# A change to a kernel

A Trainium2 kernel in Tile. Each change is traced through the code before it is run; then its result is given, and at the end why.

## The inputs

From the reference program:

~~~python
D_MODEL = 1024
BATCH = 1
SEQ = 256
DEPTH = 2
GRID_W = 64
CTX_LEN = 256
N_MIXERS = 3
CHUNK = 64
EPS = 1e-6
ALPHA = (2 * DEPTH) ** 0.25
BETA = (8 * DEPTH) ** -0.25
M_INNER = 2 * D_MODEL
M_HEADS = 4
M_DV = M_INNER // M_HEADS
M_DQK = M_DV // 2
M_CONV = 3
A_HEADS = 8
A_QLORA = 384
A_KVLORA = 256
A_DNOPE = 128
A_DROPE = 64
A_DV = 128
ROPE_BASE = 10000.0
Q_BLOCK = 128
G_HEADS = 4
G_DK = D_MODEL // (2 * G_HEADS)
G_DV = D_MODEL // G_HEADS
G_RANK = 16
G_TAU = 16.0
FFN_DIM = 2816
FFN_CONV = 3
kernel_name = "hybrid_mlstm_mla_gla_convffn_trunk"
~~~

The reference program's inputs, by name, type and shape:

~~~text
x: float32 [1, 256, 1024]
c: float32 [1, 1024]
ctx: float32 [1, 256, 1024]
c_ctx: float32 [1024]
ada_w: float32 [2, 1024, 6144]
ada_b: float32 [2, 6144]
ln_g: float32 [2, 2, 1024]
ln_b: float32 [2, 2, 1024]
ffn_w_in: float32 [2, 1024, 5632]
ffn_conv_w: float32 [2, 3, 2816]
ffn_conv_b: float32 [2, 2816]
ffn_w_out: float32 [2, 2816, 1024]
m_w_up: float32 [1, 1024, 2048]
m_conv_w: float32 [1, 3, 2048]
m_conv_b: float32 [1, 2048]
m_w_qk: float32 [1, 2048, 2048]
m_w_v: float32 [1, 2048, 2048]
m_w_gates: float32 [1, 2, 2048, 8]
m_b_gates: float32 [1, 2, 8]
m_w_og: float32 [1, 1024, 2048]
m_norm_g: float32 [1, 2048]
m_w_out: float32 [1, 2048, 1024]
a_w_dq: float32 [1, 1024, 384]
a_q_norm: float32 [1, 384]
a_w_uq: float32 [1, 384, 1536]
a_w_dkv: float32 [1, 1024, 320]
a_kv_norm: float32 [1, 256]
a_w_ukv: float32 [1, 256, 2048]
a_w_out: float32 [1, 1024, 1024]
g_w_qk: float32 [0, 1024, 1024]
g_w_v: float32 [0, 1024, 1024]
g_w_r: float32 [0, 1024, 1024]
g_w_a1: float32 [0, 2, 1024, 16]
g_w_a2: float32 [0, 2, 16, 512]
g_b_a: float32 [0, 2, 512]
g_norm_g: float32 [0, 1024]
g_w_out: float32 [0, 1024, 1024]
~~~

## The kernel

This version passes the check below. Parts that the changes do not touch are left out, as marked.

~~~python
import numpy as np
from contextlib import ExitStack
import concourse.bass as bass
import concourse.tile as tile
from concourse import mybir
F32 = mybir.dt.float32
F32R = mybir.dt.float32r
I32 = mybir.dt.int32
AF = mybir.ActivationFunctionType
ALU = mybir.AluOpType
AX = mybir.AxisListType
D = 1024
SEQ = 256
CTX = 256
T = SEQ + CTX
DEPTH = 2
GRID_W = 64
EPS = 1e-6
ALPHA = float((2 * DEPTH) ** 0.25)
F = 2816
NF = F // 128
H0 = 4
H1 = 8
DN, DR, DV = 128, 64, 128
ROPE_BASE = 10000.0
NEG = -1e30
CW = 1024
NB, NRAW, NU, NS = 3, 3, 31, 15
SUMS = 5
AHEAD = 8
QA, QB, QC = 2, 4, 6
PA, PB, PC = 0, 2, 4
VE = {1: (3, 0), 2: (3, 0), 3: (3, 0)}
ADA_U, ADA_T, ADA_Q, ADA_M, ADA_F = 1.4, 1.3, 1.6, 0.6, 1.25
NUP = 5
GROUPS = ((0, 2), (2, 4), (4, 6), (6, 8))
LOADS = [(c[0], int(c[1])) for c in "a0 r0 r1 x0 r2 a1 r3 r4 x1 a2 x2 x3 a3".split()]
STEPS = [(c[0], int(c[1])) for c in (
    "S0 W0 A0 D3 T0 D6 M0 W1 W2 S1 00 01 W3 W4 A1 03 T1 M1 02 04 10 11 S2 A2 12 T2 M2 13 14 21 "
    "S3 20 A3 24 T3 22 23 M3 31 32 33 34 30").split()]
TAIL = {"mout": 4, "aout": 7, "fout1": 6}
WIDE = {"mout": 5, "aout": 7, "fout1": 10}
YTAIL = 3
def _stat(w, m, kt0, nkt):
    k = w.shape[0] // 128
    a = w.reshape(k, 128, w.shape[1])[kt0:kt0 + nkt, :, m * 128:(m + 1) * 128]
    return a.transpose(1, 0, 2).reshape(128, nkt * 128)
def _mov(w, kt0, nkt):
    k = w.shape[0] // 128
    return w.reshape(k, 128, w.shape[1])[kt0:kt0 + nkt].transpose(1, 0, 2).reshape(128, -1)
def _plan():
    ids, order = {}, []
    def add(key, cols, wide=False):
        if key not in ids:
            ids[key] = (len(ids), cols)
        order.append((key, wide))
    for m in range(16):
        add(("up", m, 0), 1024)
    for s in range(4):
        for c in range(4):
# ... lines 61 to 68 left out
    add(("gates", 0, 0), 256)
    for h in range(H0):
        for j in range(4):
            for c in range(2):
                add(("qk", (h * 2 + j) if j < 2 else (8 + h * 2 + j - 2), c), 1024)
    for g in range(2):
        for k in range(16):
            add(("mout", 0, k), 1024, g == 1 and k >= 16 - WIDE["mout"])
    for p in range(NF):
        add(("fin0", p, 0), 1024)
# ... lines 79 to 83 left out
    for n in ("y21", "y22", "yt4"):
        for j in range(6):
            if (n, j) == ("yt4", 6 - YTAIL):
                for c, m in enumerate((3, 3, 2)):
                    add(("dkv", 0, c), m * 320)
            add((n, 0, j), cols[j], n == "yt4" and j >= 6 - YTAIL)
    for c in range(2):
        add(("ukn", 0, c), 1024, True)
    for c in range(2):
        add(("uv", 0, c), 1024, True)
    for c in range(4):
        add(("dq", 0, c), 768)
    for c, n in enumerate((2, 1)):
        add(("uqr", 0, c), n * 512)
    for c in range(3):
# ... lines 99 to 107 left out
def _pack(i):
    ids, _ = _plan()
    ws = np.zeros((len(ids), 128, CW), np.float32)
    gz = np.concatenate([i["m_w_gates"][0, 0], i["m_w_gates"][0, 1]], axis=1)
    ukv = i["a_w_ukv"][0].reshape(256, H1, DN + DV)
    uq = i["a_w_uq"][0].reshape(384, H1, DN + DR)
    ukn = np.ascontiguousarray(ukv[:, :, :DN]).reshape(256, H1 * DN)
    uv = np.ascontiguousarray(ukv[:, :, DN:]).reshape(256, H1 * DV)
    uqn = np.ascontiguousarray(uq[:, :, :DN]).reshape(384, H1 * DN)
    uqr = np.ascontiguousarray(uq[:, :, DN:]).reshape(384, H1 * DR)
    qn_blocks = np.concatenate([_stat(uqn, h, 0, 3) for h in range(H1)], axis=1)
    kn_blocks = np.concatenate([_stat(ukn, h, 0, 2) for h in range(H1)], axis=1)
    dkv_s = (0, 3, 6)
    for key, (n, cols) in ids.items():
        kind, a, c = key
        if kind == "up":
            b = _stat(i["m_w_up"][0], a, 0, 8)
        elif kind == "og":
            b = _mov(i["m_w_og"][0][:, a * 512:(a + 1) * 512], 2 * c, 2)
        elif kind == "gates":
            b = gz.reshape(16, 128, 16).transpose(1, 0, 2).reshape(128, 256)
        elif kind[0] in "vy":
            x, y = {"11": (0, 0), "t1": (0, 1), "21": (1, 0), "t4": (1, 0)}.get(kind[1:], (1, 1))
            q = (i["m_w_v"] if kind[0] == "v" else i["ffn_w_out"])[0][:, (2 * a + y) * 512:(2 * a + y + 1) * 512]
            b = np.concatenate([q[k * 128:(k + 1) * 128] for k in (4 * c + x, 4 * c + 2 + x)[:cols // 512]], axis=1)
        elif kind == "qk":
            b = _stat(i["m_w_qk"][0], a, 8 * c, 8)
        elif kind == "mout":
            b = _mov(i["m_w_out"][0], c, 1)
        elif kind in ("fin0", "fin1"):
            b = _stat(i["ffn_w_in"][int(kind[-1])], a + NF * c, 0, 8)
        elif kind in ("fout0", "fout1"):
            b = _mov(i["ffn_w_out"][int(kind[-1])], c, 1)
        elif kind == "dkv":
            b = _mov(i["a_w_dkv"][0], dkv_s[c], cols // 320)
        elif kind == "dq":
            b = _mov(i["a_w_dq"][0], 2 * c, 2)
        elif kind == "ukn":
            b = kn_blocks[:, c * 1024:(c + 1) * 1024]
        elif kind == "uv":
            b = _mov(uv, c, 1)
        elif kind == "uqn":
            b = qn_blocks[:, c * 1024:(c + 1) * 1024]
        elif kind == "uqr":
            b = _mov(uqr, 2 * c, cols // 512)
        elif kind == "aout":
            b = _mov(i["a_w_out"][0], c, 1)
        ws[n, :, :cols] = b
    def col(a):
        a = np.asarray(a)
        k = a.shape[-1] // 128
        a = a.reshape(a.shape[:-1] + (k, 128))
        return np.moveaxis(a, -1, 0).reshape(128, -1)
    bg = np.zeros((128, 1), np.float32)
    for z in range(2):
        bg[32 * z:32 * z + 4, 0] = i["m_b_gates"][0, z, :4]
        bg[64 + 32 * z:64 + 32 * z + 4, 0] = i["m_b_gates"][0, z, 4:]
    parts = {
        "cond": np.stack([col(i["c"][0]), col(i["c_ctx"])], -1).reshape(128, 16),
        "ln_g": col(i["ln_g"]), "ln_b": col(i["ln_b"]),
# ... lines 168 to 180 left out
    rows = SEQ // GRID_W
    row = np.repeat(np.arange(rows, dtype=np.float32), GRID_W)
    cl = np.tile(np.arange(GRID_W, dtype=np.float32), rows)
    nf = DR // 4
# ... lines 185 to 189 left out
    rope = np.stack([np.tile(cc, (1, H1)), np.tile(ss, (1, H1))], 0).astype(np.float32)
# ... lines 191 to 202 left out
class Stream:
    def __init__(self, k, ids, order, ws):
        self.k, self.ids, self.order, self.ws = k, ids, order, ws
        self.n = len(order)
# ... lines 207 to 212 left out
        self.bufs = [(0, [("raw", NRAW)] * NRAW)]
# ... lines 214 to 219 left out
    def ring(self, j):
        return [x for x in self.bufs if x[0] <= j][-1]
    def skip(self, n):
        self.nl = self.ns = self.nu = n
    def _room(self):
        if self.nl >= self.n:
            return False
        j0, ring = self.ring(self.nl)
        tag = ring[(self.nl - j0) % len(ring)][0]
        return [self.tags[j] for j in self.raw].count(tag) < [x[0] for x in ring].count(tag)
    def _load(self):
# ... lines 231 to 234 left out
        tag, bufs = ring[(j - j0) % len(ring)]
        t = k.pool.tile([128, CW], F32, tag=tag, name="raw", bufs=bufs)
# ... lines 237 to 239 left out
        elif key[0] not in ("vt2", "yt2"):
# ... lines 241 to 244 left out
    def _sum(self, j):
        key = self.order[j][0]
        if key[0] in ("vt1", "yt1"):
            nc, pin = self.k.nc, self.k.tc.keep_in_program_order
            t2, b11, b22, b12 = [self.raw[i][:, :self.ids[key][1]] for i in range(j - 3, j + 1)]
            pin(nc.vector.tensor_add(b22, b22, b12))
            pin(nc.vector.tensor_add(t2, b22, b11))
            pin(nc.vector.tensor_add(b12, b12, b11))
    def _split(self):
# ... lines 254 to 259 left out
        while self.nsum < min(j + SUMS, self.n):
# ... lines 261 to 263 left out
            self.nsum += 1
        raw = self.raw.pop(j)
        if wide:
            h, l = [k.pool.tile([128, CW], F32R, tag="u", name="wu", bufs=NU) for _ in range(2)]
        else:
            w = k.pool.tile([128, 2, CW], F32R, tag="w", name="w", bufs=NB)
# ... lines 270 to 272 left out
        if key[0] == "gates":
            v = h[:, 0:512].rearrange("p (k x n) -> p k x n", x=2, n=16)
            src = src.rearrange("p (k n) -> p k n", n=16)
            k.nc.scalar.copy(v[:, :, 0], src)
            k.nc.vector.tensor_sub(v[:, :, 1], src, v[:, :, 0])
        else:
            k.nc.scalar.copy(h[:, :cols], src)
            if key[0] in ("vt2", "yt2"):
                k.nc.scalar.dma_start(k.t2d[key[0][0], key[1], key[2]][:, :cols], src)
# ... lines 282 to 286 left out
    def use(self, key, hold=False):
        i = self.nu
        assert self.order[i][0] == key, (self.order[i], key)
        self.live = [j for j in self.live if j >= i or j in self.kept]
        while self.ns < self.n and self.ns < min(i + AHEAD, self.limit) and (self.order[self.ns][1] or len(self.live) < NB):
            self._split()
        self.nu += 1
        if hold:
            self.kept.append(i)
        r = self.hl.pop(i)
        self.last = r[0]
        return r
    def pump(self, limit):
        self.limit = min(limit, self.n)
        while self.ns < self.limit and (self.order[self.ns][1] or len(self.live) < NB):
            self._split()
    def unhold(self, key=None):
        self.kept = [i for i in self.kept if key is not None and self.order[i][0][0] != key]
class K:
    def __init__(self, tc, es, off, a):
        self.tc, self.nc, self.off, self.a = tc, tc.nc, off, a
        self.pool = es.enter_context(tc.tile_pool(name="sb", bufs=1))
        self.psp = es.enter_context(tc.tile_pool(name="ps", bufs=8, space=bass.MemoryType.PSUM))
        self.dr = es.enter_context(tc.tile_pool(name="dr", bufs=1, space=bass.MemoryType.DRAM))
        self.bg, self.bg2, self.acc2, self.late = [], [], 0, []
    def u(self, name="u", dt=F32R):
        return self.pool.tile([128, 2, 512], dt, tag="u", name=name, bufs=NU)
    def uf(self, name="uf"):
        return self.pool.tile([128, 1024], F32, tag="u", name=name, bufs=NU)
    def s2(self, name="s2"):
        return self.pool.tile([128, 512], F32, tag="s2", name=name, bufs=NS)
    def hf(self, name="hf"):
        return self.pool.tile([128, 2, 256], F32R, tag="s2", name=name, bufs=NS)
    def ps(self, name="ps"):
        return self.psp.tile([128, 512], F32, tag="ps", name=name)
    def tiny(self, n, name):
        return self.pool.tile([128, n], F32, tag="tiny%d" % n, name=name, bufs=6 if n < 8 else 4 if n < 16 else 2)
    def mm3(self, out, w, x, start, stop, on=False):
        mm = self.nc.tensor.matmul
        mm(out, w[0], x[0], start=start, stop=False, skip_group_check=on)
        mm(out, w[0], x[1], start=False, stop=False, skip_group_check=on)
        mm(out, w[1], x[0], start=False, stop=stop, skip_group_check=on)
    def split(self, hi, lo, src):
        self.nc.scalar.copy(hi, src)
        self.nc.vector.tensor_sub(lo, src, hi)
    def smc(self, name):
        o, n = self.off[name]
        return self.sm[:, o:o + n]
    def step(self, q):
        if q:
            try:
                next(q[0])
            except StopIteration:
                q.pop(0)
    def tick(self, n=1, n2=0):
        for _ in range(n):
            self.step(self.bg)
        self.acc2 += n2
        while self.acc2 >= 1:
            self.step(self.bg2)
            self.acc2 -= 1
    def take_late(self):
        self.bg, self.late = self.bg + self.late, []
    def drain(self):
        while self.bg:
            self.step(self.bg)
    def setup(self):
        nc, p = self.nc, self.pool
        a = self.a
        self.sm = p.tile([128, a["sm"].shape[1]], F32, name="sm")
# ... lines 357 to 359 left out
        jp = p.tile([128, 128], I32, tag="s2", name="jp", bufs=NS)
        nc.gpsimd.iota(jp, pattern=[[1, 128]], base=0, channel_multiplier=-1)
        self.ident = p.tile([128, 128], F32, name="ident")
        nc.vector.tensor_scalar(self.ident, jp, 0.0, None, op0=ALU.is_equal)
        self.mask = p.tile([128, 2, 128], F32, name="mask")
        nc.vector.tensor_scalar(self.mask[:, 0], jp, 0.0, NEG, op0=ALU.is_gt, op1=ALU.mult)
        nc.vector.tensor_scalar(self.mask[:, 1], jp, 0.0, NEG, op0=ALU.is_lt, op1=ALU.mult)
        self.k1 = p.tile([128, 1], F32, name="k1")
        nc.vector.memset(self.k1, 1.0)
        self.zero = p.tile([128, 512], F32R, tag="s2", name="zero", bufs=NS)
        nc.vector.memset(self.zero.bitcast(F32), 0.0)
        self.keps = p.tile([128, 1], F32, name="keps")
        nc.vector.memset(self.keps, EPS)
        self.cond = p.tile([128, 8, 2], F32, name="cond")
        nc.scalar.activation(self.cond.rearrange("p a b -> p (a b)"), self.smc("cond"), AF.Silu)
        self.condr = p.tile([128, 8, 4], F32R, name="condr")
        self.split(self.condr[:, :, 0:2], self.condr[:, :, 2:4], self.cond)
        self.mod0 = p.tile([128, 2, 8, 2], F32, name="mod0")
        self.modc = {(0, c): self.mod0[:, c] for c in range(2)}
        self.gd = {}
        self.adav = p.tile([128, 32], F32, name="adav")
        nc.vector.memset(self.adav, 0.0)
        for l in range(2):
            for c in (3, 4) if l == 0 else (0, 1, 3, 4):
                self.modc[l, c] = p.tile([128, 8, 2], F32, name="mod%d%d" % (l, c))
            for c in (2, 5):
                self.gd[l, c] = self.dr.tile([2, D], F32, name="gd%d%d" % (l, c))
    def ada_split(self, g):
        r = []
        ws = self.adaw.pop(g)
        for w in ws:
            hi, lo = [self.pool.tile([128, 1024], F32R, tag="u", name="adas", bufs=NU) for _ in range(2)]
            n = 512 if g == 0 and w is ws[-1] else 1024
            for i in range(0, 1024, n):
                self.split(hi[:, i:i + n], lo[:, i:i + n], w[:, i:i + n])
            r.append((hi, lo))
        return r
    def ada_rows(self, g, parts):
        nc = self.nc
        f0, f1 = GROUPS[g]
        nf = f1 - f0
        n = 256 * nf
        pr = self.ps("adar")
        for i, (hi, lo) in enumerate(parts):
            for kk in range(1024 // n):
                k = i * (1024 // n) + kk
                c = slice(kk * n, (kk + 1) * n)
                for x in (hi, lo):
                    nc.tensor.matmul(pr[0:4, :n], self.condr[:, k, :], x[:, c], start=k == 0 and x is hi,
                                     stop=k == 7 and x is lo)
        r = self.s2("adarow")
        nc.scalar.copy(r[0:4, :n], pr[0:4, :n])
        return r
    def ada_T(self, g, r):
        nf = GROUPS[g][1] - GROUPS[g][0]
        pt = self.ps("adat")
        for i in range(2 * nf):
            self.nc.tensor.transpose(pt[:, 4 * i:4 * i + 4], r[0:4, i * 128:(i + 1) * 128], self.ident[0:4, 0:4])
        return pt
    def ada_cols(self, g, pt):
        nc = self.nc
        f0, f1 = GROUPS[g]
        nf = f1 - f0
        t = self.tiny(8, "adt")[:, 0:4 * nf].rearrange("p (c f b) -> p c f b", c=2, b=2)
        p = pt[:, 0:8 * nf].rearrange("p (c f b) -> p c f b", c=2, b=4)
        b = self.smc("ada_b").rearrange("p (c f) -> p c f", c=2)[:, :, f0:f1].unsqueeze(3).to_broadcast([128, 2, nf, 2])
        nc.vector.tensor_tensor(t, p[:, :, :, 2:4], b, op=ALU.add)
        nc.vector.tensor_tensor(self.mod0[:, :, f0:f1, :], p[:, :, :, 0:2], t, op=ALU.add)
    def ada_bg(self, l, c, k0, k1, nconds):
        nc = self.nc
        if c in (2, 5):
            v = self.adav
            col = v[:, 0:8 * nconds].rearrange("p (j k) -> p k j", k=8)
        else:
            col = self.modc[l, c][:, :, 0:nconds]
        for k in range(k0, k1):
            w = self.art.pop(0)
            self.ar_load()
            for j in range(nconds):
                o = self.pool.tile([128, 1024], F32, tag="junk", name="junk", bufs=1)
                self.gate(col[0:1, k, j:j + 1])
                nc.vector.scalar_tensor_tensor(o, w, 1.0, self.bc[j], op0=ALU.mult, op1=ALU.mult,
                                               accum_out=col[:, k, j:j + 1])
                yield
        b = self.smc("ada_c")[:, 48 * l + 8 * c + k0:48 * l + 8 * c + k1].unsqueeze(2).to_broadcast([128, k1 - k0, nconds])
        col = col[:, k0:k1]
        nc.vector.scalar_tensor_tensor(col, col, 1.0 if c in (1, 4) else 0.0, b, op0=ALU.add, op1=ALU.add)
        if c in (2, 5):
            t = self.pool.tile([128, 32], F32, tag="adat", name="adat", bufs=1)
            nc.vector.transpose(t, v)
            for q in range(4):
                nc.sync.dma_start(self.gd[l, c].rearrange("j (k q i) -> q (j k) i", q=4, i=32)[q, 0:8 * nconds],
                                  t[32 * q:32 * q + 8 * nconds])
    def gate(self, ap):
        self.nc.scalar.copy(ap, self.st.last[0:1, 0:1].bitcast(F32))
    def ar_load(self):
        if self.arq:
            l, c, k = self.arq.pop(0)
            w = self.pool.tile([128, 1024], F32, tag=("ar", "ar", "ar1")[self.nar % 3], name="ar", bufs=(2, 2, 1)[self.nar % 3])
            self.nar += 1
            self.nc.sync.dma_start(w, self.a["adaT"][l, c, k])
            self.art.append(w)
    def ada_all(self, items):
        nc = self.nc
        self.bc = []
        for j in range(2):
            r = self.pool.tile([128, 1024], F32, tag="acc", name="bc", bufs=2)
# ... lines 467 to 469 left out
        self.arq = [(l, c, k) for l, c, k0, k1 in items for k in range(k0, k1)]
        self.art, self.nar = [], 0
        for _ in range(2):
            self.ar_load()
        for _ in range(2):
            yield
        for r in self.bc:
            nc.scalar.activation(r, r, AF.Silu)
        yield
        for l, c, k0, k1 in items:
            yield from self.ada_bg(l, c, k0, k1, 2 if l == 0 or c < 2 else 1)
        self.bc = None
    def mod_tiles(self, ks):
        nc = self.nc
        sh, sc = self.modc[0, 0], self.modc[0, 1]
        for k in ks:
            x = self.xT[k]
            for g in range(2):
                c = 1 - g
                v = x[:, g * 256:(g + 1) * 256]
                if g == 0:
                    nc.vector.tensor_scalar(v, v, sc[:, k, c:c + 1], sh[:, k, c:c + 1], op0=ALU.mult, op1=ALU.add)
                else:
                    nc.scalar.activation(v, v, AF.Identity, bias=sh[:, k, c:c + 1], scale=sc[:, k, c:c + 1])
            if k == 0:
                self.h_split(k)
        for k in ks:
            if k > 0:
                self.h_split(k)
    def h_split(self, k):
        h = self.u("hT")
        self.split(h[:, 0, :], h[:, 1, :], self.xT[k])
        self.hT.append(h)
    def start_up(self):
        nc, st = self.nc, self.st
        self.hT = []
        self.xcd = self.dr.tile([16, 128, 512], F32, name="xcd")
        self.xmd = self.dr.tile([16, 128, 512], F32, name="xmd")
        self.t2d = {(n, p, j): self.dr.tile([128, 1024], F32, name="t2d")
                    for n, a, b in (("v", 2, 4), ("y", 1, 6)) for p in range(a) for j in range(b)}
        self.xA, self.x1, self.xc, self.xcr = {}, {}, [], []
        w, ps, raws = [], [], []
        src = self.a["ada_w"][0]
        self.adaw, self.xT = {}, []
        for op, g in LOADS:
            f0, f1 = GROUPS[g] if op != "r" else (0, 0)
            if op == "a":
                wd = 128 * (f1 - f0)
                nk = 512 // wd
                self.adaw[g] = []
                for k in range(8):
                    if k % nk == 0:
                        t = self.uf("adaw")
                        self.adaw[g].append(t)
                    ap = bass.AP(tensor=src.tensor, offset=src.offset + k * 128 * 6 * D + f0 * 128,
                                 ap=[[6 * D, 128], [D, 2], [1, wd]])
                    c = k % nk * 2 * wd
                    nc.sync.dma_start(t[:, c:c + 2 * wd].rearrange("p (a b) -> p a b", a=2), ap)
            elif op == "x":
                for i in range(f0, f1):
                    x = self.s2("xT")
                    nc.sync.dma_start(x, self.a["tokT"][i])
                    self.xT.append(x)
            else:
                n, _ = st.ids["up", g, 0]
                r = self.pool.tile([128, 1024], F32, tag="raw" if g < 3 else "ar", name="raw0",
                                   bufs=NRAW if g < 3 else 2)
                nc.sync.dma_start(r, st.ws[n])
                raws.append(r)
        def wsplit(m):
            if m < 3:
                t = self.pool.tile([128, 2, CW], F32R, tag="w", name="w", bufs=NB)
                h, l = t[:, 0], t[:, 1]
            elif m == 3:
                h, l = [self.pool.tile([128, CW], F32R, tag="acc", name="w0", bufs=2) for _ in range(2)]
            else:
                h, l = [self.pool.tile([128, CW], F32R, tag="u", name="w0", bufs=NU) for _ in range(2)]
            self.split(h, l, raws[m])
            w.append((h, l))
            ps.append(self.ps("up"))
        def part(g, ms):
            for m in ms:
                for k in range(*GROUPS[g]):
                    c = slice(k * 128, (k + 1) * 128)
                    self.mm3(ps[m], (w[m][0][:, c], w[m][1][:, c]), (self.hT[k][:, 0], self.hT[k][:, 1]),
                             k == 0, k == 7)
        e = mybir.EngineType
        idle = self.ps("idle")
        rows = {}
        with self.tc.manual_schedule(engines={e.PE, e.DVE, e.Activation}):
            for op, g in STEPS:
                if op == "S":
                    rows[g] = self.ada_split(g)
                elif op == "A":
                    rows[g] = self.ada_rows(g, rows[g])
                elif op == "T":
                    rows[g] = self.ada_T(g, rows[g])
                elif op == "M":
                    self.ada_cols(g, rows.pop(g))
                    self.mod_tiles(range(*GROUPS[g]))
                elif op == "W":
                    wsplit(g)
                elif op == "D":
                    for _ in range(g):
                        nc.tensor.matmul(idle, self.zero[:, 0:128], self.zero, start=True, stop=True)
                else:
                    part(int(op), [g])
        for m in range(NUP):
            self.up_evac(m, ps[m])
    def conv(self, ps, w3, b, tmp, n):
        nc = self.nc
        nseg = n // 256
        nc.scalar.activation(tmp[:, :n], ps[:, :n], AF.Identity, bias=b, scale=w3[1])
        t3 = tmp[:, :n].rearrange("p (s t) -> p s t", s=nseg)
        p3 = ps[:, :n].rearrange("p (s t) -> p s t", s=nseg)
        nc.vector.scalar_tensor_tensor(t3[:, :, 1:256], p3[:, :, 0:255], w3[0], t3[:, :, 1:256],
                                       op0=ALU.mult, op1=ALU.add)
        nc.vector.scalar_tensor_tensor(t3[:, :, 0:255], p3[:, :, 1:256], w3[2], t3[:, :, 0:255],
                                       op0=ALU.mult, op1=ALU.add)
        nc.scalar.activation(tmp[:, :n], tmp[:, :n], AF.Silu)
    def up_evac(self, m, ps):
        mcw, mcb = self.smc("mcw"), self.smc("mcb")
        raw = self.s2("xr")
        self.nc.scalar.copy(raw, ps)
        j = m // 2
        if m % 2:
            xm = self.u("xm")
            self.split(xm[:, 0], xm[:, 1], ps)
            self.xA[2, j], self.xA[3, j] = xm[:, :, 0:256], xm[:, :, 256:512]
        else:
            self.x1[j] = xm = self.u("x1")
            self.split(xm[:, 0, 0:256], xm[:, 1, 0:256], ps[:, 0:256])
            self.xA[1, j] = xm[:, :, 0:256]
        self.nc.gpsimd.dma_start(self.xmd[m], raw)
        tmp = self.s2("cv")
        self.conv(ps, [mcw[:, j * 16 + m:j * 16 + m + 1] for j in range(3)], mcb[:, m:m + 1], tmp, 512)
        self.nc.gpsimd.dma_start(self.xcd[m], tmp)
    def w_up(self):
        st = self.st
        for m in range(NUP, 16):
            w = st.use(("up", m, 0))
            ps = self.ps("up")
            for k in range(8):
                c = slice(k * 128, (k + 1) * 128)
                self.mm3(ps, (w[0][:, c], w[1][:, c]), (self.hT[k][:, 0], self.hT[k][:, 1]), k == 0, k == 7)
            self.up_evac(m, ps)
            self.tick(0, ADA_U)
    def xc_load(self, k):
        pin = self.tc.keep_in_program_order
        if k < 16:
            x = self.s2("xcr")
            pin(self.nc.scalar.dma_start(x, self.xcd[k]))
            self.xcr.append(x)
        if len(self.xcr) > 3 or k >= 16:
            x = self.xcr.pop(0)
            u = self.u("xc")
            pin(self.nc.scalar.copy(u[:, 0], x))
            self.nc.vector.tensor_sub(u[:, 1], x, u[:, 0])
            self.xc.append(u)
    def tokmm(self, key, s, x, evac, each=None):
# ... lines 630 to 632 left out
        for c in range(nk // 2):
            w = st.use((key, s, c))
            for kk in range(2):
                k = 2 * c + kk
                for t in range(4):
                    ts = slice(t * 128, (t + 1) * 128)
                    cs = slice(kk * 512, (kk + 1) * 512)
                    self.mm3(pss[t], (x[k][:, 0, ts], x[k][:, 1, ts]), (w[0][:, cs], w[1][:, cs]),
                             k == 0, k == nk - 1)
            self.tick(1, ADA_T)
            if each is not None:
                each(s, c)
        for t in range(4):
            evac(s, t, pss[t])
    def w_og(self):
        self.od = self.dr.tile([H0, 4, 128, 512], F32, name="od")
        def evac(s, t, ps):
            o = self.s2("o")
            self.nc.scalar.activation(o, ps, AF.Sigmoid)
            self.nc.scalar.dma_start(self.od[s, t], o)
        for s in range(4):
            self.tokmm("og", s, self.hT, evac)
        self.hT = None
    def x_sums(self):
# ... lines 657 to 659 left out
        def load(j):
            r[j] = [self.s2("xs1"), self.s2("xs2")]
            for i in range(2):
                nc.gpsimd.dma_start(r[j][i], self.xmd[2 * j + i])
# ... lines 664 to 666 left out
        for j in range(8):
            x1, x2 = r.pop(j)
            nc.vector.tensor_sub(x2[:, b], x1[:, b], x2[:, b])
            nc.vector.tensor_sub(x1[:, b], x1[:, a], x1[:, b])
            nc.vector.tensor_sub(x1[:, a], x2[:, b], x1[:, a])
            nc.vector.tensor_add(x2[:, a], x2[:, a], x1[:, a])
            yield
            if j < 6:
                load(j + 2)
            u = self.u("s23")
            self.split(u[:, 0], u[:, 1], x1)
            self.xA["S2", j], self.xA["S3", j] = u[:, :, a], u[:, :, b]
            u = self.x1.pop(j)
            self.split(u[:, 0, b], u[:, 1, b], x2[:, b])
            self.xA["S1", j] = u[:, :, b]
            if j % 2 == 0:
                u4 = self.u("s4")
            c = (a, b)[j % 2]
            self.split(u4[:, 0, c], u4[:, 1, c], x2[:, a])
            self.xA["S4", j] = u4[:, :, c]
            yield
    def w_v(self):
        nc, st, A = self.nc, self.st, self.xA
        self.vd = self.dr.tile([H0, 4, 128, 512], F32, name="vd")
        def prod(ps, a, w, h, j, on=False):
            for b in range(2):
                ts = slice(b * 128, (b + 1) * 128)
                cs = slice(h * 512, (h + 1) * 512)
                self.mm3(ps[b], (a[:, 0, ts], a[:, 1, ts]), (w[0][:, cs], w[1][:, cs]), j == 0 and not on, j == 7, on)
        def pair(name):
            return [self.ps(name) for _ in range(2)]
        def put(s, t, v):
            nc.gpsimd.dma_start(self.vd[s, t], v)
        for p in range(2):
            p6, p1, p7, p5 = [pair("tok") for _ in range(4)]
            for i in range(4):
                for name, ps, x in (("vt2", p6, "S2"), ("v11", p1, 1), ("vt3", p7, "S3"), ("vt1", p5, "S1")):
                    w = st.use((name, p, i))
                    for h in range(2):
# ... lines 706 to 738 left out
    def gates(self):
        gp = self.ps("gates")
        w = self.st.use(("gates", 0, 0))[0]
        for k in range(16):
            for x in range(2):
                self.nc.tensor.matmul(gp[0:32], w[:, k * 32:(k + 1) * 32], self.xc[k][:, x],
                                      start=k == 0 and x == 0, stop=k == 15 and x == 1)
        return gp
    def gate_chain(self, gp):
# ... lines 748 to 750 left out
        R = slice(0, 64)
        sel = self.pool.tile([32, 128], F32R, tag="s2", name="sel", bufs=NS)
# ... lines 753 to 775 left out
        def scan(o, x, op):
            nc.vector.tensor_tensor_scan(o[0:32], on[0:32], x[0:32], 0.0, op0=ALU.mult, op1=op)
            yield
            nc.vector.tensor_tensor_scan(o[32:64, 0:256][:, ::-1], on[32:64, 0:256], x[32:64, 0:256][:, ::-1],
                                         0.0, op0=ALU.mult, op1=op)
            nc.vector.tensor_tensor_scan(o[32:64, 256:512][:, ::-1], on[32:64, 0:256], x[32:64, 256:512][:, ::-1],
                                         o[32:64, 0:1], op0=ALU.mult, op1=op)
            yield
# ... lines 784 to 789 left out
        self.ad = self.dr.tile([2, 4, 512], F32, name="ad")
# ... lines 791 to 793 left out
        for _ in range(5):
# ... lines 795 to 800 left out
        self.gcol = self.pool.tile([128, 2, 4, 64], F32, tag="s2", name="gcol", bufs=NS)
# ... lines 802 to 820 left out
    def s_mm(self, h):
        nc = self.nc
        q = [self.qk.pop((h, 0)), self.qk.pop((h, 1))]
        kk = [self.qk.pop((h, 2)), self.qk.pop((h, 3))]
        pc = self.ps("sc")
# ... lines 826 to 837 left out
        S = []
# ... lines 839 to 843 left out
    def head(self, h, S, big=False):
# ... lines 845 to 855 left out
        P = []
        for g in range(3):
            jbs = [0, 1] if g == 0 else [g + 1]
            if big:
                w = self.uf("W")
                W = [w[:, 0:512], w[:, 512:1024]]
            else:
                W = [self.s2("W0"), self.s2("W1")]
# ... lines 864 to 893 left out
            R = self.tiny(4, "R")
# ... lines 895 to 979 left out
        nc.scalar.activation(ss, ss, AF.Sqrt, bias=self.keps, scale=1.0 / 512.0)
# ... lines 981 to 996 left out
    def bcast(self, row, name):
        ts = []
        for h in range(2):
            t = self.s2(name)
            self.nc.gpsimd.dma_start(t, row[:, h * 512:(h + 1) * 512].to_broadcast([128, 512]))
            ts.append(t)
        return ts
# ... lines 1004 to 1047 left out
    def ln_mod_cols(self, ln, l, c, cond):
        nc = self.nc
        A = self.tiny(8, "lnA")
        B = self.tiny(8, "lnB")
        g = self.smc("ln_g")[:, ln * 8:(ln + 1) * 8]
        b = self.smc("ln_b")[:, ln * 8:(ln + 1) * 8]
        sc = self.modc[l, c + 1][:, :, cond]
        sh = self.modc[l, c][:, :, cond]
        nc.vector.tensor_tensor(A, g, sc, op=ALU.mult)
        nc.vector.tensor_tensor(B, b, sc, op=ALU.mult)
        nc.vector.tensor_tensor(B, B, sh, op=ALU.add)
        return A, B
# ... lines 1060 to 1083 left out
    def ln_x(self, ln, zs, dst):
        nc = self.nc
        g = self.bcast(self.a["ln_g"][ln:ln + 1, :], "gr")
        b = self.bcast(self.a["ln_b"][ln:ln + 1, :], "br")
        yield
        for t in range(2):
            for h in range(2):
                c = slice(h * 512, (h + 1) * 512)
                nc.vector.tensor_tensor(zs[t][:, c], zs[t][:, c], g[h], op=ALU.mult)
                nc.vector.tensor_tensor(zs[t][:, c], zs[t][:, c], b[h], op=ALU.add)
                nc.gpsimd.dma_start(dst[t][:, c], zs[t][:, c])
                yield
    def outmm(self, key, ks, act, pss, toks, nk, nt, last=False, n2=0):
        def mms(k, w, t, ps, cs):
            hi, lo = act(k)
            ts = slice(toks + t * 128, toks + (t + 1) * 128)
            self.mm3(ps, (hi[:, ts], lo[:, ts]), (w[0][:, cs], w[1][:, cs]), k == 0, k == nk - 1)
        ks = list(ks)
# ... lines 1102 to 1116 left out
    def acc4(self, fine=False):
        r = []
        for t in range(2):
            cuts = (0, 512, 768, 1024) if fine and t else (0, 512, 1024)
            r.append([(self.ps("y")[:, 0:b - a], slice(a, b)) for a, b in zip(cuts, cuts[1:])])
        return r
    def res_load(self, src, t0):
        xs = []
        for t in range(2):
            hs = []
            for h in range(2):
                x = self.s2("xres")
                self.nc.gpsimd.dma_start(x, src[t0 + t][:, h * 512:(h + 1) * 512])
                hs.append(x)
            xs.append(hs)
        return xs
    def ffn_half(self, ps, w, hT, g):
        gs = slice(g * 256, (g + 1) * 256)
        for k in range(8):
            c = slice(k * 128, (k + 1) * 128)
            hi, lo = hT(k)
            self.mm3(ps[:, gs], (w[0][:, c], w[1][:, c]), (hi[:, gs], lo[:, gs]), k == 0, k == 7)
    def ffn_pre(self, l, hT):
        r = []
        for n in range(NB):
            w = self.st.use(("fin%d" % l, n // 2, n % 2), hold=True)
            ps = self.ps("fin")
            self.ffn_half(ps, w, hT, 0)
            r.append((w, ps))
        return r
# ... lines 1147 to 1194 left out
    def act_sums(self, j, x1, x2):
# ... lines 1196 to 1199 left out
        d = self.dr.tile([128, 768], F32, name="fd")
# ... lines 1201 to 1214 left out
        nc, st, A = self.nc, self.st, self.fa
        pin = self.tc.keep_in_program_order
        parts = [("2", i) for i in range(6)] + [("S4", i) for i in range(6)] + [("3", i) for i in range(6)]
# ... lines 1218 to 1235 left out
        def prod(ps, x, w, i, bs=(0, 1), on=False):
            for h in range(2 if i < 5 else 1):
                j = 2 * i + h
                a = A[x, j]
                for b in bs:
                    ts = slice(b * 128, (b + 1) * 128)
                    cs = slice(h * 512, (h + 1) * 512)
                    self.mm3(ps[b], (a[:, 0, ts], a[:, 1, ts]), (w[0][:, cs], w[1][:, cs]), j == 0 and not on, j == 10, on)
        def pair():
            return [self.ps("y") for _ in range(2)]
        lo, hi = slice(0, 512), slice(512, 1024)
# ... lines 1247 to 1290 left out
        def add(g, c, ps, bs=(0, 1)):
            for b in bs:
                t = self.s2("zp")
                zz = z[2 * g + b][:, c]
                nc.vector.tensor_tensor(t, ps[b], gate[g][:, c], op=ALU.mult)
                nc.vector.scalar_tensor_tensor(zz, zz, ALPHA, t, op0=ALU.mult, op1=ALU.add)
                nc.vector.bn_stats(stats[2 * g + b][:, c.start // 512], zz)
        def last():
            for b in range(2):
                add(1, hi, vv, (b,))
                yield
# ... lines 1302 to 1323 left out
        ws = [(i, st.use(("yt4", 0, i), hold=True)) for i in range(6 - YTAIL, 6)]
# ... lines 1325 to 1343 left out
    def rms(self, ps, n, dst):
        nc = self.nc
        ss = self.tiny(1, "rs")
        nc.scalar.activation(dst, ps, AF.Square, accum_out=ss)
        nc.scalar.activation(ss, ss, AF.Sqrt, bias=self.keps, scale=1.0 / n)
        nc.vector.reciprocal(ss, ss)
        nc.vector.tensor_scalar(dst, ps, ss, None, op0=ALU.mult)
    def rope_rows(self, out, src, t, n):
        nc = self.nc
        r = self.s2("rp")
        cc, ss = self.ropet[t]
        v = lambda ap: ap.rearrange("p (g two f) -> p g two f", two=2, f=16)
        nc.vector.tensor_tensor(v(r[:, :n]), v(src)[:, :, ::-1, :], v(ss[:, :n]), op=ALU.mult)
        nc.vector.tensor_tensor(out, src, cc[:, :n], op=ALU.mult)
        nc.vector.tensor_tensor(out, out, r[:, :n], op=ALU.add)
    def dkv_mm(self, hT, wd):
        rows = [self.ps("dkv"), self.ps("dkv")]
        for k in range(8):
            w = wd[k // 3]
            c = slice((k % 3) * 320, (k % 3 + 1) * 320)
            hi, lo = hT(k)
            self.tick(k % 2)
            for t in range(2):
                ts = slice(t * 128, (t + 1) * 128)
                self.mm3(rows[t][:, :320], (hi[:, ts], lo[:, ts]), (w[0][:, c], w[1][:, c]), k == 0, k == 7)
        return rows
    def dkv_rows(self, rows, t0):
        nc = self.nc
        out = []
# ... lines 1373 to 1415 left out
    def uv(self, ts):
        for t in ts:
            ts = slice(t * 128, (t + 1) * 128)
            for h in range(2):
                ps = self.ps("v1")
                c = slice(h * 512, (h + 1) * 512)
                for k in range(2):
                    self.mm3(ps, (self.ckT[k][:, 0, ts], self.ckT[k][:, 1, ts]),
                             (self.wv[k][0][:, c], self.wv[k][1][:, c]), k == 0, k == 1)
                u = self.u("v1")
                self.split(u[:, 0], u[:, 1], ps)
                self.v1.append(u)
    def mla_ctx(self, hc):
        self.wd = [self.st.use(("dkv", 0, c), hold=True) for c in range(3)]
        self.ckT = [self.u("ckT0"), self.u("ckT1")]
        self.krT = self.u("krT")
        self.nc.vector.memset(self.krT[64:128, 1].bitcast(F32), 0.0)
        self.dkv_T(self.dkv_rows(self.dkv_mm(hc, self.wd), 0), 0)
    def rope_load(self):
        self.ropet = []
        for t in range(2):
            r = self.pool.tile([128, 2, 512], F32, tag="ar", name="rope", bufs=2)
            self.nc.sync.dma_start(r, self.a["rope"][:, t * 128:(t + 1) * 128, :].rearrange("a p f -> p a f"))
            self.ropet.append((r[:, 0], r[:, 1]))
    def mla_kv(self):
        st = self.st
        self.wk = [st.use(("ukn", 0, c)) for c in range(2)]
        self.wv = [st.use(("uv", 0, c)) for c in range(2)]
        self.kn = [self.u("kn") for _ in range(H1)]
        self.v1 = []
    def mla(self, hl):
        nc, st = self.nc, self.st
        st.limit = [x[0] for x in st.order].index(("aout", 0, 0))
        rows = self.dkv_rows(self.dkv_mm(hl, self.wd), 2)
# ... lines 1450 to 1496 left out
        scale = float((DN + DR) ** -0.5)
        qr = []
        for t in range(2):
            r = self.s2("qr")
            self.rope_rows(r, pss[t], t, 512)
            u = self.pool.tile([128, H1, 2, 64], F32R, tag="u", name="qrs", bufs=NU)
# ... lines 1503 to 1524 left out
        def rotary(i):
            pt = self.ps("qrT")
            for j in range(2):
                for t in range(2):
                    nc.tensor.transpose(pt[:, j * 256 + t * 128:j * 256 + (t + 1) * 128],
                                        qr[t][:, 2 * i + j].rearrange("p a b -> p (a b)").bitcast(F32), self.ident)
            u = self.pool.tile([128, 512], F32R, tag="s2", name="qrT", bufs=NS)
            nc.scalar.copy(u, pt)
            qrT.append(u)
        krT = self.krT
        def scores(h):
            Ps = []
            for t in range(2):
# ... lines 1538 to 1544 left out
                P = self.s2("P1")
# ... lines 1546 to 1551 left out
        def trans(h, Ps):
            PT = []
# ... lines 1554 to 1564 left out
        def attend(h, PT):
            ps = self.ps("o1")
            for s in range(4):
                vu = v[s * 2 + h // 4]
                vc = slice((h % 4) * 128, (h % 4 + 1) * 128)
                pc = slice((s % 2) * 256, (s % 2 + 1) * 256)
                self.mm3(ps[:, 0:256], (vu[:, 0, vc], vu[:, 1, vc]), (PT[s // 2][:, 0, pc], PT[s // 2][:, 1, pc]),
                         s == 0, s == 3)
            if h % 2 == 0:
                oT.append(self.u("oT"))
            oc = slice((h % 2) * 256, (h % 2 + 1) * 256)
            self.split(oT[-1][:, 0, oc], oT[-1][:, 1, oc], ps[:, 0:256])
# ... lines 1577 to 1599 left out
def build(tc, off, a, out):
    es = ExitStack()
    with es:
# ... lines 1603 to 1619 left out
        S = None
        tt = None
        k.hn = {}
        for h in range(H0):
# ... lines 1624 to 1635 left out
            S = k.s_mm(h)
# ... lines 1637 to 1653 left out
        x1d = k.dr.tile([4, 128, D], F32, name="x1d")
        gb = {}
        h0 = [k.u("h0") for _ in range(8)]
        def after0(pss, xr, gate, g, ln, l, c, dst, xdst):
            cond = 1 - g
            A, B = k.ln_mod_cols(ln, l, c, cond)
            yield from k.ln_rows(pss, xr, gate)
            zs = k.zs
            yield from k.ln_T(zs, A, B, dst, g == 1)
            if xdst is not None:
                k.late.append(k.ln_x(ln, zs, xdst))
# ... lines 1665 to 1688 left out
        x2d = k.dr.tile([2, 128, D], F32, name="x2d")
        def half(us):
            return lambda i: tuple(us[i // 2][:, n, (i % 2) * 256:(i % 2 + 1) * 256] for n in range(2))
        hc, hl = half(hcu), half(hlu)
        def mid(g, zs, stats, first=None):
            if g is None:
                st.limit = kv0 + PA
                k.rope_load()
                k.mla_ctx(hc)
                return
            return norm1(g, zs, stats, first)
        def norm1(g, zs, stats, first):
            A, B = k.ln_mod_cols(1, 1, 0, 1 - g)
            if first is not None:
                first()
                hlu.extend([k.u("hl") for _ in range(4)])
            yield from k.z_norm(zs, stats)
            yield from k.ln_T(zs, A, B, hl if g else hc, g == 1)
            if g:
                k.late.append(k.ln_x(1, zs, [x2d[0], x2d[1]]))
# ... lines 1709 to 1737 left out
        x3d = k.dr.tile([2, 128, D], F32, name="x3d")
# ... lines 1739 to 1760 left out
def kernel(**inputs):
# ... lines 1762 to 1767 left out
    for n, v in arrays.items():
        feeds["in_" + n] = v
        aps[n] = nc.dram_tensor("in_" + n, v.shape, mybir.dt.from_np(v.dtype), kind="ExternalInput").ap()
    out = nc.dram_tensor("out_0_dram", (SEQ, D), F32, kind="ExternalOutput").ap()
# ... lines 1772 to 1776 left out
~~~

## The check

Each version is built for the chip and then run in the instruction-level simulator with its race detector on. The run must end, and the outputs must be finite and agree with the reference within bounds. A version can fail by a data race, a semaphore race, a deadlock, NaN or inf, wrong values, a read of memory that it has not written, or a refusal by the build. The simulator fills memory that was never written with NaN and refuses most reads of bytes that still belong to an earlier tile. Tile gives a tile its slot at its first write; tiles of one tag take their slots in the order in which the code first writes them, while other ready work may be reordered; a deadlock over slots is found when the kernel is built. The race detector takes semaphore waits and drains, with what follows from them, as order. Queue order serves between TensorE's matmuls and transposes, except in the row-tile case below; on another engine it does not order a compute instruction's write after an earlier compute instruction's read, whatever the distance. It also counts as data races, when nothing orders them, two engines on one PSUM bank and 32-partition quadrant, reads included; two matmuls from different row tiles of one tiling mode into one bank and quadrant; and two Pool instructions in which different Q7 cores both read or both write the same 16 partitions, the cores being counted from each operand's start partition. A wait on an engine's compute instruction covers its earlier compute instructions. Most reads of SBUF or PSUM bytes last written under another tensor's name are refused, padding included.

## Change 1, to the kernel above

~~~diff
--- before.py
+++ after.py
@@ -34,10 +34,12 @@
 ADA_U, ADA_T, ADA_Q, ADA_M, ADA_F = 1.4, 1.3, 1.6, 0.6, 1.25
 NUP = 5
 GROUPS = ((0, 2), (2, 4), (4, 6), (6, 8))
-LOADS = [(c[0], int(c[1])) for c in "a0 r0 r1 x0 r2 a1 r3 r4 x1 a2 x2 x3 a3".split()]
-STEPS = [(c[0], int(c[1])) for c in (
-    "S0 W0 A0 D3 T0 D6 M0 W1 W2 S1 00 01 W3 W4 A1 03 T1 M1 02 04 10 11 S2 A2 12 T2 M2 13 14 21 "
-    "S3 20 A3 24 T3 22 23 M3 31 32 33 34 30").split()]
+LOADS = [(c[0], int(c[1])) for c in "a0 a1 x0 r0 r1 r2 x1 r3 a2 r4 x2 a3 x3".split()]
+STEPS = (
+    "S00 A00 S01 S02 S03 S10 A01 A02 A03 S11 C0 D4 T0 O0 S12 A10 A11 A12 S13 E0 E1 A13 D3 W00 H0 V00 H1 C1 W10 T1 O1 "
+    "V10 W20 E2 E3 H2 V01 H3 V11 V02 W30 W01 S20 W11 S21 V12 V20 V30 S22 V21 V22 V13 S23 V31 V32 W21 A20 A21 A22 W40 "
+    "A23 V23 C2 T2 V14 O2 S30 E4 W31 E5 H4 V03 V33 H5 V04 A30 V24 V40 S31 V50 S32 V51 A31 V41 A32 S33 V42 A33 V52 "
+    "W41 V53 C3 T3 O3 V43 E6 V44 V54 V34 H6 V60 V61 V62 E7 H7 V70 V71 V72 V63 V73 V74 V64").split()
 TAIL = {"mout": 4, "aout": 7, "fout1": 6}
 WIDE = {"mout": 5, "aout": 7, "fout1": 10}
 YTAIL = 3
@@ -384,31 +386,19 @@
                 self.modc[l, c] = p.tile([128, 8, 2], F32, name="mod%d%d" % (l, c))
             for c in (2, 5):
                 self.gd[l, c] = self.dr.tile([2, D], F32, name="gd%d%d" % (l, c))
-    def ada_split(self, g):
-        r = []
-        ws = self.adaw.pop(g)
-        for w in ws:
-            hi, lo = [self.pool.tile([128, 1024], F32R, tag="u", name="adas", bufs=NU) for _ in range(2)]
-            n = 512 if g == 0 and w is ws[-1] else 1024
-            for i in range(0, 1024, n):
-                self.split(hi[:, i:i + n], lo[:, i:i + n], w[:, i:i + n])
-            r.append((hi, lo))
-        return r
-    def ada_rows(self, g, parts):
-        nc = self.nc
-        f0, f1 = GROUPS[g]
-        nf = f1 - f0
-        n = 256 * nf
-        pr = self.ps("adar")
-        for i, (hi, lo) in enumerate(parts):
-            for kk in range(1024 // n):
-                k = i * (1024 // n) + kk
-                c = slice(kk * n, (kk + 1) * n)
-                for x in (hi, lo):
-                    nc.tensor.matmul(pr[0:4, :n], self.condr[:, k, :], x[:, c], start=k == 0 and x is hi,
-                                     stop=k == 7 and x is lo)
+    def ada_split(self, w):
+        hi, lo = [self.pool.tile([128, 1024], F32R, tag="u", name="adas", bufs=NU) for _ in range(2)]
+        self.split(hi, lo, w)
+        return hi, lo
+    def ada_mm(self, pr, i, parts):
+        for x in parts:
+            for kk in range(2):
+                k = 2 * i + kk
+                self.nc.tensor.matmul(pr[0:4], self.condr[:, k, :], x[:, kk * 512:(kk + 1) * 512],
+                                      start=k == 0 and x is parts[0], stop=k == 7 and x is parts[1])
+    def ada_copy(self, pr):
         r = self.s2("adarow")
-        nc.scalar.copy(r[0:4, :n], pr[0:4, :n])
+        self.nc.scalar.copy(r[0:4], pr[0:4])
         return r
     def ada_T(self, g, r):
         nf = GROUPS[g][1] - GROUPS[g][0]
@@ -479,23 +469,17 @@
         for l, c, k0, k1 in items:
             yield from self.ada_bg(l, c, k0, k1, 2 if l == 0 or c < 2 else 1)
         self.bc = None
-    def mod_tiles(self, ks):
+    def mod_tile(self, k):
         nc = self.nc
         sh, sc = self.modc[0, 0], self.modc[0, 1]
-        for k in ks:
-            x = self.xT[k]
-            for g in range(2):
-                c = 1 - g
-                v = x[:, g * 256:(g + 1) * 256]
-                if g == 0:
-                    nc.vector.tensor_scalar(v, v, sc[:, k, c:c + 1], sh[:, k, c:c + 1], op0=ALU.mult, op1=ALU.add)
-                else:
-                    nc.scalar.activation(v, v, AF.Identity, bias=sh[:, k, c:c + 1], scale=sc[:, k, c:c + 1])
-            if k == 0:
-                self.h_split(k)
-        for k in ks:
-            if k > 0:
-                self.h_split(k)
+        x = self.xT[k]
+        for g in range(2):
+            c = 1 - g
+            v = x[:, g * 256:(g + 1) * 256]
+            if g == 0:
+                nc.vector.tensor_scalar(v, v, sc[:, k, c:c + 1], sh[:, k, c:c + 1], op0=ALU.mult, op1=ALU.add)
+            else:
+                nc.scalar.activation(v, v, AF.Identity, bias=sh[:, k, c:c + 1], scale=sc[:, k, c:c + 1])
     def h_split(self, k):
         h = self.u("hT")
         self.split(h[:, 0, :], h[:, 1, :], self.xT[k])
@@ -536,44 +520,52 @@
                                    bufs=NRAW if g < 3 else 2)
                 nc.sync.dma_start(r, st.ws[n])
                 raws.append(r)
-        def wsplit(m):
-            if m < 3:
-                t = self.pool.tile([128, 2, CW], F32R, tag="w", name="w", bufs=NB)
-                h, l = t[:, 0], t[:, 1]
-            elif m == 3:
-                h, l = [self.pool.tile([128, CW], F32R, tag="acc", name="w0", bufs=2) for _ in range(2)]
-            else:
-                h, l = [self.pool.tile([128, CW], F32R, tag="u", name="w0", bufs=NU) for _ in range(2)]
-            self.split(h, l, raws[m])
-            w.append((h, l))
-            ps.append(self.ps("up"))
-        def part(g, ms):
-            for m in ms:
-                for k in range(*GROUPS[g]):
+        def wsplit(m, i):
+            if i == 0:
+                if m < 3:
+                    t = self.pool.tile([128, 2, CW], F32R, tag="w", name="w", bufs=NB)
+                    h, l = t[:, 0], t[:, 1]
+                elif m == 3:
+                    h, l = [self.pool.tile([128, CW], F32R, tag="acc", name="w0", bufs=2) for _ in range(2)]
+                else:
+                    h, l = [self.pool.tile([128, CW], F32R, tag="u", name="w0", bufs=NU) for _ in range(2)]
+                w.append((h, l))
+                ps.append(self.ps("up"))
+            c = slice(i * 512, (i + 1) * 512)
+            self.split(w[m][0][:, c], w[m][1][:, c], raws[m][:, c])
+        e = mybir.EngineType
+        idle = self.ps("idle")
+        rows, parts = {}, {}
+        with self.tc.manual_schedule(engines={e.PE, e.DVE, e.Activation}):
+            for step in STEPS:
+                op, n = step[0], [int(x) for x in step[1:]]
+                g = n[0]
+                if op == "S":
+                    parts[g, n[1]] = self.ada_split(self.adaw[g][n[1]])
+                elif op == "A":
+                    if n[1] == 0:
+                        rows[g] = self.ps("adar")
+                    self.ada_mm(rows[g], n[1], parts.pop((g, n[1])))
+                elif op == "C":
+                    rows[g] = self.ada_copy(rows[g])
+                elif op == "T":
+                    rows[g] = self.ada_T(g, rows[g])
+                elif op == "O":
+                    self.ada_cols(g, rows.pop(g))
+                elif op == "E":
+                    self.mod_tile(g)
+                elif op == "H":
+                    self.h_split(g)
+                elif op == "W":
+                    wsplit(g, n[1])
+                elif op == "V":
+                    k, m = n
                     c = slice(k * 128, (k + 1) * 128)
                     self.mm3(ps[m], (w[m][0][:, c], w[m][1][:, c]), (self.hT[k][:, 0], self.hT[k][:, 1]),
                              k == 0, k == 7)
-        e = mybir.EngineType
-        idle = self.ps("idle")
-        rows = {}
-        with self.tc.manual_schedule(engines={e.PE, e.DVE, e.Activation}):
-            for op, g in STEPS:
-                if op == "S":
-                    rows[g] = self.ada_split(g)
-                elif op == "A":
-                    rows[g] = self.ada_rows(g, rows[g])
-                elif op == "T":
-                    rows[g] = self.ada_T(g, rows[g])
-                elif op == "M":
-                    self.ada_cols(g, rows.pop(g))
-                    self.mod_tiles(range(*GROUPS[g]))
-                elif op == "W":
-                    wsplit(g)
-                elif op == "D":
+                else:
                     for _ in range(g):
                         nc.tensor.matmul(idle, self.zero[:, 0:128], self.zero, start=True, stop=True)
-                else:
-                    part(int(op), [g])
         for m in range(NUP):
             self.up_evac(m, ps[m])
     def conv(self, ps, w3, b, tmp, n):
~~~

### Trace

1. The hunks in order.
 - Constants: `LOADS` is reordered. `STEPS` becomes a list of strings with one or two digits, and new letters C, O, E, H, V replace M and the bare digit pairs.
 - Ada helpers: `ada_split` takes one 1024-wide tile (tag "u"). `ada_mm` accumulates into `pr[0:4]` (tag "ps"). `ada_copy` moves the result to an "s2" tile.
 - `mod_tiles` becomes `mod_tile(k)`, without its `h_split` calls.
 - `start_up`: `wsplit(m, i)` splits 512 columns at a time, `part` is gone, and op V issues one `mm3` group step for a given k and m, with flags `k == 0, k == 7`.

2. `LOADS`. The same thirteen items appear, a0–a3, x0–x3 and r0–r4. The r items come in the order r0, r1, r2, r3, r4, so `raws[m]` keeps its index. The x items are in order, so `xT[k]` is too. All go through `nc.sync.dma_start`; the tags and counts are unchanged.

3. Shapes of the ada path. In the load, wd = 256 and nk = 2, so `adaw[g]` holds four tiles of 1024 columns, with k = 2i and 2i+1 at columns 0 and 512. `ada_mm` uses `k = 2 * i + kk` and `x[:, kk * 512:(kk + 1) * 512]`, which agrees. For g = 0 the order is A00, A01, A02, A03. The first matmul has k = 0 on hi, start=True; the last has k = 7 on lo, stop=True. Group 1 runs A10, A11, A12, A13; groups 2 and 3 are also in order. Each C follows its group's fourth A, and each T follows its C. Operands are F32R from SBUF into PSUM, with ScalarE copying out, so all are legal. This path closes.

4. "u" slots. Is there a slot deadlock? The code writes 16 adaw tiles first. S00 to S03, S10, S11 and S12 then add 14, which makes 30 of 31 if nothing were released. S13 needs two more, but S00's raw tile has been released after its split, and the pair of S00 after A00, which stands earlier in program order. Later splits follow A's that release pairs. The eight hT tiles and the two tiles of m = 4 come in while adaw tiles are going away. No cycle shows.

5. "s2" slots. Eight xT, `zero`, `jp` and one adarow at a time stay below 15. `jp` is last read in setup and `zero` in the D steps. This closes.

6. Order of E, H and O. O0 precedes E0 and E1, O1 precedes E2 and E3, O2 precedes E4 and E5, O3 precedes E6 and E7. H0 follows E0 and H1 follows E1; then H2, H3, H4, H5, H6, H7 each follow their own E. `self.hT.append(h)` therefore gives index k. No hT is used before it is made: V10 follows H1, V20 follows H2, V40 follows H4, V60 follows H6 and V70 follows H7.

7. Weight halves. `w.append` runs at W00, W10, W20, W30, W40 in that order, so `w[m]` is right. Half 0 covers k = 0–3 and half 1 covers k = 4–7. V03 needs W30, which is earlier. V40 needs W01, V43 needs W31, V44 needs W41; each stands earlier in the list. A read of an unsplit half does not occur.

8. PSUM slots. At most idle, five "up", one adar and one adat are live, which is eight banks. `idle` is done after D3, before most of the "up" tiles are written. No shortage shows.

9. Do the V steps keep the accumulation flags right? `k, m = n`, and `mm3` gets `k == 0` as start and `k == 7` as stop. That is right only if k = 0 comes first and k = 7 last for every m. The lists, extracted by m:
 - m = 0: k = 0, 1, 2, 3, 4, 5, 6, 7.
 - m = 1: k = 0, 1, 2, 3, 5, 4, 6, 7.
 - m = 2: k = 0, 1, 2, 3, 4, 5, 6, 7.
 - m = 3: V13, V23, V03, V33, V53, V43, V63, V73, so k = 1, 2, 0, 3, 5, 4, 6, 7.
 - m = 4: V14, V04, V24, V44, V54, V34, V74, V64, so k = 1, 0, 2, 4, 5, 3, 7, 6.
 The first three begin at 0. m = 3 and m = 4 do not.

10. Following m = 3. V13 issues `mm(out, w[0], x[0], start=False, ...)` as the first write of `ps[3]`. No start has been given in that tile. The Trainium skill's page on PSUM says that a group whose first matmul lacks the first flag adds onto whatever lies there where an earlier matmul left the bit set, and overwrites where it is clear. V23 adds likewise. Then V03 has start=True on its first matmul: it clears the bits and overwrites the 128 × 512 output. The products of k = 1 and k = 2 are lost. The final `ps[3]` holds the sum over k = 0, 3, 4, 5, 6, 7 only.

11. Following m = 4. V14 is the first write, without start; V04 then wipes it, so k = 1 is lost. V74 passes stop=True and V64 follows with start=False, a further accumulate after the stop. The PSUM page says the last flag has no effect on the bits, so V64's product still lands on silicon.

12. Could the loss be harmless? `self.up_evac(m, ps[m])` copies `ps` to `xmd`, to `xA` and through `conv` to `xcd`; nothing recomputes it. A missing 128 or 256 of 1024 contraction rows is a large error in up-projection tiles 3 and 4. So the version cannot give the right numbers on any schedule.

13. Is something met before the comparison? First writes of "ps" tiles ahead of V13 are adar0, idle, adat0, adar1, up0, adat1, up1, up2: eight tiles in eight banks. `ps[3]` is the ninth. If earlier tiles took fresh banks, it sits in a released one, where adar, adat or idle left bits set (idle on all 128 partitions and 512 columns, adar on the first quadrant). Adding there reads bytes last written under another tile's name, which the check refuses. If the slot is instead fresh, the accumulate meets never-written bytes or overwrites, depending on the initial bits. Which bank is handed out is not in the printed lines.

14. A further guard: `mm3` passes `skip_group_check=on`, False here, whereas `w_v` sets `on` when it adds without a start. So a check on groups is live for V13 and for V64 after V74. Its exact test and the stage at which it acts are not shown.

15. Weighing. The certain fault is the order of V13, V23 before V03 and V14 before V04 against `k == 0`. It ends in wrong up-projection tiles if nothing stops the run. It would be met earlier, at V13, as an accumulate onto a PSUM tile that holds no data of its own, whose bytes were last written by an earlier tile. The forecast is a failure, most likely as that read of another tile's data, with finite wrong values as the next candidate and a refusal by the group check after it.

Verdict before the run: it reads memory that it has not written, or goes out of bounds (chance of passing: 3 in 100).

### Result

The version read memory that it had not written, or went out of bounds.

~~~text
RuntimeError: Attempt to read data for psum tensor up_332 (id: 9) accessed memory that's potentially conflicting with
  - adar_194 (line 323, 
~~~

## Trying a fix

Steps 9, 10 and 13 found it: V13 adds into the fresh `up` tile `up_332` with start False, over bytes of the released `adar_194`. The message is cut after line 323. Each tile's V list must supply its own first and last flags, keeping the new order.

~~~diff
--- before.py
+++ after.py
@@ -561,7 +561,8 @@
                 elif op == "V":
                     k, m = n
+                    ks = [int(s[1]) for s in STEPS if s[0] == "V" and int(s[2]) == m]
                     c = slice(k * 128, (k + 1) * 128)
                     self.mm3(ps[m], (w[m][0][:, c], w[m][1][:, c]), (self.hT[k][:, 0], self.hT[k][:, 1]),
-                             k == 0, k == 7)
+                             k == ks[0], k == ks[-1])
                 else:
                     for _ in range(g):
~~~

V13 and V14 now start their tiles and V73 and V64 stop them, while tiles 0 to 2 keep their flags. Every list holds each k from 0 to 7 once, so no product is wiped. The patch adds no tile. What remains is a race in the new schedule that the early stop hid; the counts of u, s2 and PSUM slots fit, so a pass is likely. Chance of passing: 90 in 100.

The patched version passed the check.

The pass confirms the flags taken from each tile's own V list, and that the new order fits its slots and brings no race the check sees; the patched version was not run on a chip. The patch cures the fault: each up-projection tile clears its bits at its first V step and keeps all eight products. It gives up no part of the new order and adds no wait. The code shows no other place to mend.

## Why change 1 failed

The deciding rule is that a matmul without a start adds to the old contents where an earlier matmul left the bits set, and that the check refuses most reads of bytes last written under another tensor's name, this one included. The refusal comes from the check's text; the adding is the behaviour cited in step 10. In the earlier kernel `part` ran the groups of every m in ascending order, so `k == 0` was also the first matmul issued.

A chip would be harmed (not run): by the skill's PSUM page the start at V03 clears the bank's bits and overwrites, so `ps[3]` loses k = 1 and 2, and `ps[4]` loses k = 1.

The trace in hindsight. The forecast before the first run was right. Step 9 decided it by listing k for each m; steps 10 and 13 carried it to V13 and the released bank.

The result settles step 13's doubt: the bank held an `adar` tile's data and was not fresh. On step 14 it shows only that the group check did not stop this version first. Step 11's loss for m = 4 is a second instance of the same fault; the patched version lacks it, since V14 then starts the group and V64 ends it. Its pass also bears out steps 4, 5 and 8, which found enough slots.

To carry over. When a change reorders the contraction steps of PSUM accumulations, interleaved or not, list the issue order for each output tile and check that the start flag falls on the first matmul issued there, not on index 0.
